# A change to a kernel

A Trainium2 kernel in raw Bass. Each change is traced through the code before it is run; then its result is given, and at the end why.

## The inputs

From the reference program:

~~~python
D_MODEL = 1024
BATCH = 1
SEQ = 256
DEPTH = 2
DEC_BATCH = 8
DEC_SEQ = 16
PAST_LEN = 256
CHUNK = 64
N_META = 16
HEAD_DIM = 64
N_HEADS_A = D_MODEL // (2 * HEAD_DIM)
N_HEADS_B = D_MODEL // (2 * HEAD_DIM)
N_KV_B = 2
GROUP_B = N_HEADS_B // N_KV_B
WINDOW = 128
WINDOW_CHUNKS = WINDOW // CHUNK
Q_BLOCK = 128
D_FF = 2816
N_EXPERTS = 8
TOP_K = 2
MOE_FF = 1408
EPS = 1e-6
NEG = -1e30
WIDTH_A = N_HEADS_A * HEAD_DIM
WIDTH_B = N_HEADS_B * HEAD_DIM
KV_WIDTH_B = N_KV_B * HEAD_DIM
OFF_QA = 0
OFF_KA = OFF_QA + WIDTH_A
OFF_VA = OFF_KA + WIDTH_A
OFF_FA = OFF_VA + WIDTH_A
OFF_QB = OFF_FA + N_HEADS_A
OFF_KB = OFF_QB + WIDTH_B
OFF_VB = OFF_KB + KV_WIDTH_B
IN_COLS = OFF_VB + KV_WIDTH_B
N_DENSE = (DEPTH + 1) // 2
N_MOE = DEPTH // 2
kernel_name = 'hybrid_fox_swa_stream_step'
_drawn_inputs = setup_inputs
def setup_inputs(seed: int = 0) -> dict:
    key = jax.random.key(seed)
    ks = jax.random.split(key, 28)
    f32 = jnp.float32
    def nrm(k, shape, scale=1.0):
        return jax.random.normal(k, shape, f32) * scale
    swa_rows = min(WINDOW, PAST_LEN)
    return {
        'x_prompt': nrm(ks[0], (BATCH, SEQ, D_MODEL)),
        'x_sample': nrm(ks[1], (DEC_BATCH, DEC_SEQ, D_MODEL)),
        'cache_fox_k': nrm(ks[2], (DEPTH, DEC_BATCH, PAST_LEN, N_HEADS_A, HEAD_DIM)),
        'cache_fox_v': nrm(ks[3], (DEPTH, DEC_BATCH, PAST_LEN, N_HEADS_A, HEAD_DIM)),
        'cache_fox_logf': jax.nn.log_sigmoid(2.0 + nrm(ks[4], (DEPTH, DEC_BATCH, PAST_LEN, N_HEADS_A))),
        'cache_swa_k': nrm(ks[5], (DEPTH, DEC_BATCH, swa_rows, N_KV_B, HEAD_DIM)),
        'cache_swa_v': nrm(ks[6], (DEPTH, DEC_BATCH, swa_rows, N_KV_B, HEAD_DIM)),
        'meta_tokens': nrm(ks[7], (N_META, D_MODEL)),
        'g_attn': 1.0 + nrm(ks[8], (DEPTH, D_MODEL), 0.05),
        'w_in': nrm(ks[9], (DEPTH, D_MODEL, IN_COLS), D_MODEL ** -0.5),
        'b_f': 2.0 + nrm(ks[10], (DEPTH, N_HEADS_A), 0.1),
        'qn_a': 1.0 + nrm(ks[11], (DEPTH, HEAD_DIM), 0.05),
        'kn_a': 1.0 + nrm(ks[12], (DEPTH, HEAD_DIM), 0.05),
        'qn_b': 1.0 + nrm(ks[13], (DEPTH, HEAD_DIM), 0.05),
        'kn_b': 1.0 + nrm(ks[14], (DEPTH, HEAD_DIM), 0.05),
        'sinks': nrm(ks[15], (DEPTH, N_HEADS_B)),
        'w_out': nrm(ks[16], (DEPTH, D_MODEL, D_MODEL), D_MODEL ** -0.5),
        'g_ffn': 1.0 + nrm(ks[17], (DEPTH, D_MODEL), 0.05),
        'w_gate': nrm(ks[18], (N_DENSE, D_MODEL, D_FF), D_MODEL ** -0.5),
        'w_up': nrm(ks[19], (N_DENSE, D_MODEL, D_FF), D_MODEL ** -0.5),
        'w_down': nrm(ks[20], (N_DENSE, D_FF, D_MODEL), D_FF ** -0.5),
        'w_router': nrm(ks[21], (N_MOE, D_MODEL, N_EXPERTS), D_MODEL ** -0.5),
        'b_router': nrm(ks[22], (N_MOE, N_EXPERTS), 0.01),
        'we_gate': nrm(ks[23], (N_MOE, N_EXPERTS, D_MODEL, MOE_FF), D_MODEL ** -0.5),
        'we_up': nrm(ks[24], (N_MOE, N_EXPERTS, D_MODEL, MOE_FF), D_MODEL ** -0.5),
        'we_down': nrm(ks[25], (N_MOE, N_EXPERTS, MOE_FF, D_MODEL), MOE_FF ** -0.5),
    }
def setup_inputs(seed=0):
    import zlib
    import numpy as np
    out = dict(_drawn_inputs(seed))
    spreads = {}
    factors = {'sinks': 2.748}
    for name, (base, spread) in spreads.items():
        noise = np.random.default_rng([zlib.crc32(name.encode()), seed]).standard_normal(out[name].shape)
        drawn = base * np.exp(spread * noise) if base else spread * noise
        out[name] = jnp.asarray(drawn.astype(out[name].dtype))
    for name, factor in factors.items():
        out[name] = (out[name] * factor).astype(out[name].dtype)
    return out
~~~

## The kernel

This version passes the check below. Parts that the changes do not touch are left out, as marked.

~~~python
from contextlib import ExitStack
import numpy as np
import concourse.bass as bass
from concourse import mybir
ALU = mybir.AluOpType
ACT = mybir.ActivationFunctionType
F32 = mybir.dt.float32
F32R = mybir.dt.float32r
U32 = mybir.dt.uint32
I32 = mybir.dt.int32
AX_X = mybir.AxisListType.X
P = 128
DEPTH = 2
D = 1024
KD = D // P
HD = 64
NMETA, SEQ = 16, 256
# ... lines 18 to 20 left out
T = TP + TSM
# ... lines 22 to 42 left out
NT = TM // P
# ... lines 44 to 58 left out
def shape_tables():
# ... lines 60 to 87 left out
    for j in range(NPAIR):
        lo, hi = -2.0 ** -(j + 1), -2.0 ** -(j + 5)
        negslope[:, j, 0] = lo
        negslope[:, j, 1] = hi
        negslope[:, j, 2] = np.where((p // 32) % 2 == 0, lo, hi)
        negslope[:, j, 3] = np.where(row_h == 0, lo, hi)
    bmask = (np.arange(TSM)[:, None] // TSEQ == np.arange(64)[None, :] // 2 % BS).astype(f)
    tri_strict = (p[:, None] < p[None, :]).astype(f)
    iota = np.broadcast_to(p[None, :], (P, P))
    first = np.broadcast_to((np.arange(E)[None, :] < np.arange(E)[:, None]).reshape(1, 64), (P, 64))
    tokid = (np.arange(NT) * P)[None, :] + p[:, None]
    parts = [("ident", ident), ("pm", pm), ("ones", np.ones((P, P))),
             ("mean", np.full((P, P), 1.0 / D)),
             ("negtri", negtri), ("newtri", newtri), ("cmask", cmask), ("mmask", mmask), ("smask", smask), ("dist", dist),
             ("negslope", negslope), ("bmask", bmask), ("tris", tri_strict), ("iota", iota), ("first", first),
             ("tokid", tokid), ("spare", TM + p)]
    off, cols, at = {}, [], 0
    for name, a in parts:
        a = np.asarray(a, f).reshape(P, -1)
        off[name] = (at, a.shape[1])
        cols.append(a)
        at += a.shape[1]
    return np.concatenate(cols, axis=1), off
_TABLES, TO = shape_tables()
NTAB = _TABLES.shape[1]
NTAB_ATT = TO["tris"][0]
NTAB_NORM = TO["negtri"][0]
def unit_plan():
    units = []
    for l in range(DEPTH):
        for pr in range(NPAIR):
            for kind in ("swa", "fox"):
                for s in range(2):
                    units.append(dict(l=l, kind=kind, pr=pr, what="sample", h2=0, s=s, rows=128,
                                      keys=384 if kind == "fox" else 256, d0=DS + 256 * s))
                units[-1]["last_sample"] = True
                if l < DEPTH - 1:
                    units.append(dict(l=l, kind=kind, pr=pr, what="meta", h2=0, q0=0, k0=0, rows=64, keys=NMETA, d0=DM,
                                      tiles=[(0, 0, NMETA)]))
# ... lines 127 to 132 stand in the diff
                    else:
                        units.append(dict(l=l, kind=kind, pr=pr, what="prompt", h2=h2, q0=144, k0=16, rows=128, keys=256,
                                          d0=DB, tiles=[(1, 0, P), (2, P, P)]))
                units[-1]["last"] = True
    g, of_kind = 0, dict(swa=0, fox=0)
    for n, u in enumerate(units):
        u["n"], u["g"], u["ki"] = n, g, of_kind[u["kind"]]
        of_kind[u["kind"]] += 1
        g += u.get("last", False)
# ... lines 142 to 147 stand in the diff
XNF = 4
CBODY = 6
LOOP0, LOOP1 = CBODY, 3 * CBODY
OUTS_PER_LAYER = 17
SQ_PER_LAYER = 2 * KD + NCOL
LAG = 4
VCOL, VHALF = H * HD + P + H, (H * HD + P + H) // 2
VWID, DWID, MGW = 2 * VCOL, FCH // 2 * P, KD // 2 * MB
WIDTH, AT = [], {}
for _l in range(DEPTH):
    AT["v", _l] = len(WIDTH)
    WIDTH += [VWID] * 4
    AT["col", _l] = len(WIDTH)
    WIDTH += [KD * P] * NCOL
    AT["wo", _l] = len(WIDTH)
    WIDTH += [KD * P] * KD
    if _l % 2 == 0:
        AT["gu"] = len(WIDTH)
        WIDTH += [KD * P] * (2 * FCH)
        AT["down"] = len(WIDTH)
        WIDTH += [DWID] * (2 * KD)
AT["moe"] = len(WIDTH)
MPRE = MRAW + SPL
MPER = 24
DOWN = [(0, 0), (2, 0), (0, 1), (1, 0), (1, 1), (2, 1), (3, 0), (3, 1)]
MWIDTH = [MGW] * 16 + [((MCH - MD0) if hf else MD0) * 256 for m, hf in DOWN]
WIDTH += MWIDTH + MWIDTH[:MPRE]
def build(nc, xT, params, w_vf, w_col, w_o, w_gu, w_d, w_egu, w_ed0, w_ed1, w_r, ck_fox, cv_fox, clf,
          ck_swa, cv_swa, tables, o_kfox, o_vfox, o_lf, o_kswa, o_vswa, o_y0, o_y1):
    with ExitStack() as ctx:
        def sb(name, shape, dt=F32):
            return ctx.enter_context(nc.sbuf_tensor(name, shape, dt))
        def sem(name):
            return ctx.enter_context(nc.semaphore(name))
        bank = [ctx.enter_context(nc.psum_tensor(f"bank{i}", [P, 512], F32)) for i in range(8)]
        c_rows = nc.dram_tensor("c_rows", [TM, D + E], F32).ap()
        nf_rows = nc.dram_tensor("nf_rows", [DEPTH, H, TP], F32).ap()
        nf_seqs = nc.dram_tensor("nf_seqs", [DEPTH, BS * H, 384], F32).ap()
        g_rows = nc.dram_tensor("g_rows", [TM, E], F32).ap()
# ... lines 187 to 191 left out
        def place(name, o, shape, dt=F32):
            n = int(np.prod(shape[1:]))
            assert o + n <= AREA, (name, o + n)
# ... lines 195 to 213 left out
        probT = sb("probT", [P, 3, 384])
# ... lines 215 to 219 left out
        aT, _ = place("aT", 0, [P, KD, T])
        (qk, qbd, v_tok, vb_tok, NFp, NFs, clf_sb, lbd, kc, vc, ksw, vsw, nf_pmt, osm) = ([None] * DEPTH for _ in range(14))
        for l in range(DEPTH):
# ... lines 223 to 225 left out
            v_tok[l], _o = place(f"v_tok{l}", _o, [P, 4, 512])
            vb_tok[l], _o = place(f"vb_tok{l}", _o, [P, 4, P])
# ... lines 228 to 248 left out
        ctk, _ = place("ctk", _o, [P, NT, D])
# ... lines 250 to 302 left out
        raw_copied, late_recip = sem("raw_copied"), sem("late_recip")
# ... lines 304 to 313 left out
        colroot_ready, colrecip_ready, col_done = sem("colroot_ready"), sem("colrecip_ready"), sem("col_done")
# ... lines 315 to 320 left out
        probT_done, probT_copied, av_done, y_copied = (sem(x) for x in (
            "probT_done", "probT_copied", "av_done", "y_copied"))
# ... lines 323 to 342 left out
        last_of_g = {u["g"]: u["n"] for u in UNITS if u.get("last")}
        last_sample_of_g = {u["g"]: u["n"] for u in UNITS if u.get("last_sample")}
        def pair_tile(g):
            return g % NG // 2 + (0 if g % 2 else NPAIR)
        after_sample = {u["n"]: u["g"] for u in UNITS if u.get("last_sample")}
        after_last = {u["n"]: u["g"] for u in UNITS if u.get("last")}
        def sink_col(u, t=None):
            x = 4 * u["pr"] + (2 if u["what"] == "meta" else 3 if u["what"] == "sample" else u["h2"])
# ... lines 351 to 381 left out
        def _(sp):
# ... lines 383 to 392 left out
            for l in range(DEPTH):
# ... lines 394 to 420 left out
                for m in range(RAW):
                    load(w_o[l, m], AT["wo", l] + m)
                sp.wait_ge(nf_stored, 32 * (l + 1))
                for pr in range(NPAIR):
                    prev = last_sample_of_g[max(l * NG + 2 * pr - 1, 0)]
                    if pr:
                        sp.wait_ge(scores_ready, prev + 1)
                        sp.dma_start(kc[l][:, :], ck_fox[l, pr]).then_inc(kc_loaded, 16)
                        sp.wait_ge(nf_added, UNITS[prev]["ki"] + 1)
                    for s in range(2):
                        rows = nf_seqs[l, 16 * pr + 8 * s:16 * pr + 8 * s + 8, :]
                        sp.dma_start(nf_smp[:, s, :], rows.unsqueeze(1).to_broadcast([8, TSEQ, 384])).then_inc(nfs_loaded, 16)
                    if pr:
                        sp.wait_ge(av_done, prev + 1)
                        sp.dma_start(vc[l][:, :], cv_fox[l, pr]).then_inc(vc_loaded, 16)
                        sp.wait_ge(nf_added, UNITS[last_of_g[l * NG + 2 * pr - 1]]["ki"] + 1)
                    sp.dma_start(nf_pmt[l][:, :], nf_rows[l, 2 * pr:2 * pr + 2, :].rearrange("(o h) t -> o (h t)", o=1)
                                 .to_broadcast([P, 2 * TP])).then_inc(nfp_loaded, 16)
                for m in range(RAW, KD):
                    load(w_o[l, m], AT["wo", l] + m)
# ... lines 441 to 451 left out
            def load_moe(src, m, it=None):
# ... lines 453 to 455 left out
                elif m < RAW:
# ... lines 457 to 465 left out
            sp.wait_ge(av_done, len(UNITS))
# ... lines 467 to 493 left out
        def _(pool):
# ... lines 495 to 503 left out
            for l in range(DEPTH):
# ... lines 505 to 513 left out
                for i, (t0, r) in enumerate(QT):
                    pool.dma_start(o_vfox[l, t0:t0 + r, :], v_tok[l][0:r, i, :]).then_inc(out_done, 16)
                    pool.dma_start(o_vswa[l, t0:t0 + r, :], vb_tok[l][0:r, i, :]).then_inc(out_done, 16)
# ... lines 517 to 525 left out
                def finish(x):
                    c = COLS[x]
                    pool.wait_ge(col_done, l * NCOL + x + 1)
                    if c < 4 or c > 8:
                        dst = qbd[l][:, c if c < 4 else c - 5, :].rearrange("p (b h q) -> p b h q", b=BS, h=2)
                        for h2 in range(2):
                            last = nc.gpsimd.tensor_copy(
                                dst[64 * h2:64 * h2 + 64, :, h2, :],
                                qk[l][64 * h2:64 * h2 + 64, c, TP:T].rearrange("p (b q) -> p b q", b=BS))
                        last.then_inc(qbd_ready, 1)
                    elif c < 8:
# ... lines 537 to 551 left out
                for j, u in enumerate(BY_LAYER[l]):
# ... lines 553 to 556 left out
                    elif j == 16:
# ... lines 558 to 618 left out
        def _(pe):
            mm = nc.tensor.matmul
            def mm3(out, aw, bw, start, stop):
                mm(out, aw[0], bw[0], start=start, stop=False)
                mm(out, aw[0], bw[1], start=False, stop=False)
                return mm(out, aw[1], bw[0], start=False, stop=stop)
            def keep_clock(b, p, n):
                pe.wait_ge(lo_ready, p + 1)
                for _ in range(n):
                    mm(bank[b][:, 0:T], WH[:, p % SPL, 0:P], WH[:, p % SPL, 0:T], start=True, stop=True)
# ... lines 629 to 642 left out
            def norm(l, w):
                pe.wait_ge(sq_used, l * SQ_PER_LAYER + (KD + NCOL) * w + KD)
                mm(bank[6][:, 0:T], mean, sqsum, start=True, stop=True).then_inc(mean_done, 1)
            def logits(k):
                pe.wait_ge(a_ready, k + 1)
                for i, (t0, r) in enumerate(TT):
                    last = mm(bank[3 + i][:, 0:E], aT[:, k, t0:t0 + r], wr[:, k, :], start=(k == 0), stop=(k == KD - 1))
                return last
            def scores(u):
                n, l, pr, rows, keys = u["n"], u["l"], u["pr"], u["rows"], u["keys"]
                S = bank[SB[n % 4]]
                fox = u["kind"] == "fox"
                qc, kk = (pr, 4 + pr) if fox else (9 + pr, 8)
                at = max(COLS.index(qc), COLS.index(kk))
                pe.wait_ge(col_done, l * NCOL + at + 1)
                if n >= 4:
                    pe.wait_ge(exp_ready, n - 3)
                if u["what"] == "prompt":
                    h0, q0, k0 = 64 * u["h2"], u["q0"], u["k0"]
                    last = mm(S[0:rows, 0:keys], qk[l][h0:h0 + 64, qc, q0:q0 + rows], qk[l][h0:h0 + 64, kk, k0:k0 + keys],
                              start=True, stop=True)
                elif u["what"] == "meta":
                    for h2 in range(2):
                        h0 = 64 * h2
                        last = mm(S[32 * h2:32 * h2 + 32, 0:keys], qk[l][h0:h0 + 64, qc, 0:32], qk[l][h0:h0 + 64, kk, 0:keys],
                                  start=True, stop=True)
                else:
                    s = u["s"]
                    past = PAST if fox else 128
                    d = pr if fox else 4 + pr
                    if fox:
                        pe.wait_ge(kc_loaded, 16 * (l * NPAIR + pr + 1))
                    else:
                        pe.wait_ge(swc_loaded, 32 * (l + 1))
                    pe.wait_ge(qbd_ready, l * 8 + sum(c < 4 or c > 8 for c in COLS[:COLS.index(qc) + 1]))
                    mm(S[:, past:past + P], qbd[l][:, d, 128 * s:128 * s + 128], qk[l][:, kk, TP:T], start=True, stop=True)
                    for b4 in range(4):
                        b = 4 * s + b4
                        keysT = kc[l][:, 256 * b:256 * b + 256] if fox else ksw[l][:, 128 * b:128 * b + 128]
                        last = mm(S[32 * b4:32 * b4 + 32, 0:past], qbd[l][:, d, 32 * b:32 * b + 32], keysT,
                                  start=True, stop=True, tile_position=(0, 32 * b4))
                last.then_inc(scores_ready, 1)
            def transposes(u, fill):
                n, rows, keys = u["n"], u["rows"], u["keys"]
                if n >= 2:
                    pe.wait_ge(probT_copied, n - 1)
                if fill:
                    keep_clock(2 if n % 2 else 3, AT["wo", u["l"]], fill)
                pe.wait_ge(norm_ready, n + 1)
                PT = bank[2 if n % 2 else 3]
                tiles = u["tiles"] if u["what"] != "sample" else [(None, c, P) for c in range(0, keys, P)]
                for i, (_, c, w) in enumerate(tiles):
                    last = nc.tensor.transpose(PT[0:w, P * i:P * i + rows], prob[0:rows, n % 4, c:c + w],
                                               ident[0:rows, 0:rows])
                last.then_inc(probT_done, 1)
            def av(u):
                n, l, pr, rows, keys = u["n"], u["l"], u["pr"], u["rows"], u["keys"]
                fox = u["kind"] == "fox"
                pe.wait_ge(probT_copied, n + 1)
                if u["g"] and u["g"] != UNITS[n - 1]["g"]:
                    pe.wait_ge(s_copied, u["g"])
                if u["g"] and UNITS[n - 1].get("last_sample"):
                    pe.wait_ge(y_copied, u["g"])
                pT = probT[:, n % 3, :]
                values = v_tok[l] if fox else vb_tok[l]
                c0 = 128 * pr if fox else 0
                if u["what"] != "sample":
                    for h2 in ((0, 1) if u["what"] == "meta" else (u["h2"],)):
                        h0, cols, x0 = 64 * h2, rows, 0
                        if u["what"] == "meta":
                            cols, x0 = NMETA, 32 * h2
                        for i, (t, _, w) in enumerate(u["tiles"]):
                            last = mm(bank[0][h0:h0 + 64, u["q0"]:u["q0"] + cols],
                                      values[0:w, t, c0 + h0:c0 + h0 + 64], pT[0:w, P * i + x0:P * i + x0 + cols],
                                      start=(i == 0), stop=(i == len(u["tiles"]) - 1))
                else:
                    s = u["s"]
                    nk = 3 if fox else 2
                    if fox:
                        pe.wait_ge(vc_loaded, 16 * (l * NPAIR + pr + 1))
                    mm(bank[1][:, 128 * s:128 * s + 128], pT[:, P * (nk - 1):P * nk], values[:, 3, c0:c0 + 128],
                       start=True, stop=False)
                    for i in range(nk - 1):
                        for b4 in range(4):
                            b = 4 * s + b4
                            vals = vc[l][:, (2 * b + i) * 128:(2 * b + i) * 128 + 128] if fox else vsw[l][:, 128 * b:128 * b + 128]
                            last = mm(bank[1][32 * b4:32 * b4 + 32, 128 * s:128 * s + 128],
# ... lines 730 to 735 stand in the diff
                    last = nc.tensor.transpose(bank[1][:, 256 + 128 * s:256 + 128 * s + 128], osm[l][:, 128 * s:128 * s + 128], ident)
                last.then_inc(osT_done, 1)
            pe.wait_ge(ones_ready, 1)
            for x in range(20):
                last = mm(bank[7][:, 0:T], WL[:, SPL - 1, 0:P], WL[:, SPL - 1, 0:T], start=True, stop=True)
            last.then_inc(clock_kept, 1)
            for l in range(DEPTH):
                if l == 0:
                    wh, wl = piece(0, 2)
                    for k in range(2):
                        if k:
                            split(0)
                        else:
                            pe.wait_ge(half_lo, 1)
                        act_split(0, k)
                        for x, (t0, r) in enumerate(QT):
                            t1 = max(t0, min(t0, T - P)) + P
                            for w, (c0, c1) in enumerate(((0, VHALF), (VHALF, VCOL))):
                                last = mm3(bank[x + 4 * w][:, 0:c1 - c0], act_parts(0, k, t0, t1),
                                           (wh[:, k, c0:c1], wl[:, k, c0:c1]), k == 0, False)
                    last.then_inc(piece_done, 1)
                for i in range(l == 0, 4):
                    p = AT["v", l] + i
                    split(p)
                    wh, wl = piece(p, 2)
                    act_split(2 * l, 2 * i)
                    act_split(2 * l, 2 * i + 1)
                    if l == 0 and i == 3:
                        pe.wait_ge(tab0_loaded, 16)
                        pe.wait_ge(tab_loaded, 16)
                    for x, (t0, r) in enumerate(QT):
                        t1 = max(t0, min(t0, T - P)) + P
                        for w, (c0, c1) in enumerate(((0, VHALF), (VHALF, VCOL))):
                            if l and i == 0 and w:
                                pe.wait_ge(h_added2, KD * l - 3 + x)
                            for k in range(2):
                                last = mm3(bank[x + 4 * w][:, 0:c1 - c0], act_parts(l, 2 * i + k, t0, t1),
                                           (wh[:, k, c0:c1], wl[:, k, c0:c1]), i + k == 0, i + k == 4)
                        if i == 3 and x == 0:
                            pe.wait_ge(sq_used, l * SQ_PER_LAYER + KD)
                            for y, (s0, _) in enumerate(QT):
                                col = mm(bank[0][:, 400 + E * y:400 + E * y + E], sqsum[:, s0:s0 + P], mean[:, 0:E], start=True, stop=True)
                            col.then_inc(mean_done, 1)
                    last.then_inc(piece_done, 1)
                def forget_sums():
                    pe.wait_ge(logf_ready, l + 1)
                    pe.wait_ge(va_copied, 4 * (l + 1))
                    for i, (t0, r) in enumerate(QT[:3]):
                        last = mm(bank[6][0:H, 0:TP], lf[0:r, i, :], negtri[0:r, TRI - t0:TRI - t0 + TP], start=(i == 0), stop=(i == 2))
                    last.then_inc(nf_done, 1)
                    pe.wait_ge(clf_loaded, 16 * (l + 1))
                    pe.wait_ge(lbd_ready, l + 1)
                    for c in range(2):
                        mm(bank[7][0:64, 0:PAST], clf_sb[l][:, c, :], negtri[:, TRI - P * c:TRI - P * c + PAST], start=(c == 0), stop=(c == 1))
                    for c in range(2):
                        mm(bank[7][0:64, PAST:384], clf_sb[l][:, c, :], negones, start=(c == 0), stop=False)
                    mm(bank[7][0:64, PAST:384], lbd[l][:, :], newtri, start=False, stop=True).then_inc(nf_done, 1)
                def head_mean(x):
                    i = l * SQ_PER_LAYER + KD + x
                    pe.wait_ge(sqe_ready, l * NCOL + x + 1)
                    if x >= 2:
                        pe.wait_ge(colroot_ready, l * NCOL + x - 1)
                    elif x == 0:
                        pe.wait_ge(vb_copied, 4 * (l + 1))
                    mm(bank[mean_bank(x)][:, 0:T], pm, sq[:, i % 2, :], start=True, stop=True).then_inc(sq_used, 1)
                units = BY_LAYER[l]
                NU, u0 = len(units), units[0]["n"]
                for x in range(NCOL):
                    if x == NCOL - 1:
                        pe.wait_ge(nf_copied, 2 * (l + 1))
                        scores(units[0])
                        scores(units[1])
                    if x < 4:
                        pe.wait_ge(va_copied, 4 * l + x + 1)
                    else:
                        pe.wait_ge(col_done, l * NCOL + x - 3)
                    all_features(l, bank[x % 4], AT["col", l] + x)
                    if x == 0:
                        pe.wait_ge(vb_copied, 4 * l + 3)
                        norm(l, 0)
                    if x:
                        head_mean(x - 1)
                    if x == XNF:
                        pe.wait_ge(em_ready, l + 1)
# ... lines 820 to 849 stand in the diff
                    if m >= 2:
                        pe.wait_ge(h_added, l * KD + m - 1)
                    all_features(l, bank[m % 2], AT["wo", l] + m, t0=0 if l < DEPTH - 1 else NMETA)
                    if m and l == DEPTH - 1:
                        logits(m - 1)
                if l % 2 == 0:
                    def chunk(c, it=None):
                        if c >= 2:
                            pe.wait_ge(us_ready, count(c - 1, it, CBODY))
                        for w in range(2):
                            if it is None and c == 0:
                                pe.wait_ge(h_added, (l + 1) * KD - 1 + w)
                            all_features(1, bank[2 * (c % 2) + w], AT["gu"] + 2 * c + w, it, 2 * CBODY,
                                         2 * l + 1 if it is None and c + w == 0 else None)
                            if it is None and c + w == 0:
                                norm(l, 1)
                    for c in range(LOOP0):
                        chunk(c)
                    with pe.Fori(0, (LOOP1 - LOOP0) // CBODY) as i:
                        for c in range(LOOP0, LOOP0 + CBODY):
                            chunk(c, i)
                    for c in range(LOOP1, FCH):
                        chunk(c)
                    for m in range(KD):
                        if m >= 4:
                            pe.wait_ge(h_added2, m - 3)
                        for hf in range(2):
                            p = AT["down"] + 2 * m + hf
                            split(p)
                            wh, wl = piece(p, FCH // 2)
                            for c in range(FCH // 2):
                                if m == 0 and c == 0:
                                    pe.wait_ge(hid_ready, FCH - 1 if hf else FCH // 2)
                                elif m == 0 and hf and c == FCH // 2 - 1:
                                    pe.wait_ge(hid_ready, FCH)
                                o = (hf * (FCH // 2) + c) * T
                                last = mm3(bank[4 + m % 4][:, 0:T], (wh[:, c, :], wl[:, c, :]),
                                           (hidH[:, o:o + T], hidL[:, o:o + T]),
                                           hf + c == 0, hf == 1 and c == FCH // 2 - 1)
                            last.then_inc(piece_done, 1)
            def mean_of(part, first):
                for i, (t0, r) in enumerate(TT):
                    last = mm(bank[SUMB[i]][:, 0:E], part[:, t0:t0 + r], mean[:, 0:E], start=first, stop=not first)
                return last
            def rows_of(i, hf):
# ... lines 895 to 897 left out
                elif i == 1:
                    pe.wait_ge(root_ready, 2 * DEPTH + NT - 1)
                elif i == 2:
# ... lines 901 to 917 left out
            for i in range(NT):
                for j in range(i + 1):
                    last = mm(bank[2][:, 64 + E * i:64 + E * i + E], tris if i == j else ones, mem[:, j, :], start=(j == 0), stop=(j == i))
            last.then_inc(pos_done, 1)
            for i in range(NT):
                last = mm(bank[3][0:1, 0:E], ones[:, 0:1], mem[:, i, :], start=(i == 0), stop=(i == NT - 1))
# ... lines 924 to 932 left out
            def find_slots(n, also=None):
                for e in range(E):
                    pe.wait_ge(oneh_ready, n + (e + 1))
                    F = bank[5][:, 0:2] if e == 0 else bank[3][:, 2 * e:2 * e + 2]
                    for i in range(NT):
                        last = mm(F, onehot[:, e % 2, P * i:P * i + P], slot_of[:, i, e, :], start=(i == 0), stop=(i == NT - 1))
# ... lines 939 to 941 left out
            def h_rows(x):
# ... lines 943 to 945 left out
                elif x == 4:
                    pe.wait_ge(sidx_ready, 2)
                elif x == 5:
# ... lines 949 to 955 left out
            keep_clock(4, AT["moe"], 12)
# ... lines 957 to 1018 left out
        def _(act):
# ... lines 1020 to 1024 left out
            def norm_square(l, w, k):
                if w:
                    act.wait_ge(h_added, l * KD + k + 1)
                elif l:
# ... lines 1029 to 1051 left out
            for l in range(DEPTH):
# ... lines 1053 to 1060 left out
                for i, (t0, r) in enumerate(QT):
                    A(v_tok[l][0:r, i, 0:VHALF], bank[i][0:r, 0:VHALF], ACT.Copy, scale=rsc[0:r, i, 0:1]).then_inc(va_copied, 1)
# ... lines 1063 to 1067 left out
                def head_root(x):
# ... lines 1069 to 1071 left out
                    A(rt[:, x % 2, :], bank[mean_bank(x)][:, 0:T], ACT.Sqrt).then_inc(colroot_ready, 1)
                for x in range(NCOL):
                    act.wait_ge(piece_done, AT["col", l] + x + 1)
                    square(l * SQ_PER_LAYER + KD + x, bank[x % 4][:, 0:T])
                    if x >= NCOL - 2:
                        A(qk[l][:, COLS[x], :], bank[x % 4][:, 0:T], ACT.Copy).then_inc(raw_copied, 1)
# ... lines 1078 to 1082 left out
                def exps(u):
# ... lines 1084 to 1088 left out
                    if u["kind"] == "swa":
# ... lines 1090 to 1092 left out
                def copy_T(u):
                    n, rows, keys = u["n"], u["rows"], u["keys"]
                    act.wait_ge(probT_done, n + 1)
                    if n >= 3:
                        act.wait_ge(av_done, n - 2)
                    PT = bank[2 if n % 2 else 3]
                    if keys < P:
                        last = A(probT[0:keys, n % 3, 0:rows], PT[0:keys, 0:rows], ACT.Copy)
                    else:
                        w = -(-keys // P) * P
                        last = A(probT[:, n % 3, 0:w], PT[:, 0:w], ACT.Copy)
                    last.then_inc(probT_copied, 1)
                def copy_samples(g):
                    act.wait_ge(av_done, last_sample_of_g[g] + 1)
                    A(osm[l][:, :], bank[1][:, 0:256], ACT.Copy).then_inc(osm_copied, 1)
                def take_samples(g):
                    act.wait_ge(osT_done, g + 1)
                    smp = bank[1][:, 256:512].rearrange("p (b h q) -> p b h q", b=BS, h=2)
                    for h2 in range(2):
                        last = A(aH[l][64 * h2:64 * h2 + 64, pair_tile(g), TP:T].rearrange("p (b q) -> p b q", b=BS),
                                 smp[64 * h2:64 * h2 + 64, :, h2, :], ACT.Copy)
                    last.then_inc(sH_ready, 1)
                def take_prompt(g):
                    act.wait_ge(av_done, last_of_g[g] + 1)
                    t0 = 0 if l < DEPTH - 1 else NMETA
                    A(aH[l][:, pair_tile(g), t0:TP], bank[0][:, t0:TP], ACT.Copy).then_inc(yH_ready, 1)
                units = BY_LAYER[l]
                NU, u0 = len(units), units[0]["n"]
                for i in range(NU + LAG + 2):
                    if i == 2:
                        split_high(AT["col", l] + NCOL - 1 + SPL)
                    if LAG <= i < NU + LAG:
                        copy_T(units[i - LAG])
                    if i < NU:
                        exps(units[i])
                    for ago, of, do in ((LAG + 2, after_sample, copy_samples), (LAG + 4, after_sample, take_samples),
                                        (LAG + 1, after_last, take_prompt)):
                        if i >= ago and u0 + i - ago in of:
                            do(of[u0 + i - ago])
                if l == DEPTH - 1:
                    A(rtc[:, 0, 0:1], eps_col[:, 0:1], ACT.Sqrt)
                for m in range(KD):
                    if AT["wo", l] + m + SPL < len(WIDTH):
                        split_high(AT["wo", l] + m + SPL)
# ... lines 1137 to 1245 left out
        def _(dve):
# ... lines 1247 to 1270 left out
            for l in range(DEPTH):
# ... lines 1272 to 1285 left out
                for i, (t0, r) in enumerate(QT):
# ... lines 1287 to 1289 left out
                    V.tensor_scalar(v_tok[l][0:r, i, VHALF:], bank[4 + i][0:r, 0:rest], by, None, ALU.mult)
                    V.tensor_scalar(vb_tok[l][0:r, i, :], bank[4 + i][0:r, rest:rest + P], by, None, ALU.mult).then_inc(vb_copied, 1)
# ... lines 1292 to 1301 left out
                def column(x):
# ... lines 1303 to 1310 left out
                    dve.wait_ge(colroot_ready, i + 1)
# ... lines 1312 to 1315 left out
                    V.scalar_tensor_tensor(qk[l][:, c, :], bank[x % 4][:, 0:T], g, rs[:, x % 2, :],
                                           ALU.mult, ALU.mult).then_inc(col_done, 1)
                def late_column(x, half):
                    t0, t1 = half * (T // 2), (half + 1) * (T // 2)
                    if half == 0:
                        dve.wait_ge(colroot_ready, l * NCOL + x + 1)
                        dve.wait_ge(raw_copied, 2 * l + x - (NCOL - 3))
# ... lines 1323 to 1332 left out
                    if half:
                        last.then_inc(col_done, 1)
# ... lines 1335 to 1343 left out
                def add_bias(u):
# ... lines 1345 to 1347 left out
                    if u["kind"] == "fox":
                        if u["what"] == "meta":
                            dve.wait_ge(nfp_loaded, 16 * (u["l"] * NPAIR + u["pr"] + 1))
# ... lines 1351 to 1354 left out
                        if u["what"] == "prompt":
                            dve.wait_ge(nfp_loaded, 16 * (u["l"] * NPAIR + u["pr"] + 1))
                            nf = nf_pmt[l][0:rows, u["h2"] * TP:u["h2"] * TP + keys]
                        else:
                            dve.wait_ge(nfs_loaded, 32 * (u["l"] * NPAIR + u["pr"] + 1))
                            nf = nf_smp[:, u["s"], :]
                        V.tensor_tensor(S[0:rows, 0:keys], S[0:rows, 0:keys], nf, ALU.add).then_inc(nf_added, 1)
                    else:
                        col = 2 if u["what"] == "meta" else 3 if u["what"] == "sample" else u["h2"]
                        V.scalar_tensor_tensor(S[0:rows, 0:keys], dist[0:rows, u["d0"]:u["d0"] + keys],
                                               negslope[0:rows, u["pr"], col:col + 1], S[0:rows, 0:keys],
                                               ALU.mult, ALU.add).then_inc(biased, 1)
                def add_mask(u):
# ... lines 1368 to 1371 left out
                    m = dict(prompt=cmask, meta=mmask[0:rows, :], sample=smask[:, u.get("s", 0), :])[u["what"]]
                    V.tensor_tensor(S[0:rows, keys - w:keys], S[0:rows, keys - w:keys], m, ALU.add).then_inc(biased, 1)
                def row_max(u):
# ... lines 1375 to 1377 left out
                    if u["kind"] == "fox":
# ... lines 1379 to 1393 left out
                def reciprocal(u):
                    n, rows = u["n"], u["rows"]
                    x = 8 if u["kind"] == "fox" else 20
                    if u["kind"] == "fox":
# ... lines 1398 to 1402 left out
                def take_samples(g):
                    dve.wait_ge(sH_ready, g + 1)
                    smp = bank[1][:, 256:512].rearrange("p (b h q) -> p b h q", b=BS, h=2)
                    for h2 in range(2):
                        hs = slice(64 * h2, 64 * h2 + 64)
                        last = V.tensor_tensor(aL[l][hs, pair_tile(g), TP:T].rearrange("p (b q) -> p b q", b=BS), smp[hs, :, h2, :],
# ... lines 1409 to 1411 left out
                def take_prompt(g):
                    dve.wait_ge(yH_ready, g + 1)
                    t0 = 0 if l < DEPTH - 1 else NMETA
                    V.tensor_tensor(aL[l][:, pair_tile(g), t0:TP], bank[0][:, t0:TP], aH[l][:, pair_tile(g), t0:TP].bitcast(F32),
                                    ALU.subtract).then_inc(y_copied, 1)
                units = BY_LAYER[l]
                NU, u0 = len(units), units[0]["n"]
                for i in range(NU + LAG + 2):
                    new, old = (units[i] if i < NU else None), (units[i - 2] if 2 <= i < NU + 2 else None)
# ... lines 1421 to 1424 left out
                    if new:
                        add_bias(new)
                    if old and old["kind"] == "swa":
                        add_sink(old)
                    if old and old["kind"] == "fox":
                        reciprocal(old)
                    if new and new["kind"] == "fox":
                        add_mask(new)
                    if new:
                        row_max(new)
                    if old and old["kind"] == "swa":
                        reciprocal(old)
                    if new and new["kind"] == "swa":
                        max_with_sink(new)
                    for ago, of, do in ((LAG + 5, after_sample, take_samples), (LAG + 1, after_last, take_prompt)):
                        if i >= ago and u0 + i - ago in of:
                            do(of[u0 + i - ago])
                if l == DEPTH - 1:
                    dve.wait_ge(out_done, 16 * DEPTH * OUTS_PER_LAYER)
                for m in range(KD):
                    p = AT["wo", l] + m
# ... lines 1446 to 1501 left out
            steps = [0]
            def step(ins):
                steps[0] += 1
                ins.then_inc(route, 1)
                dve.wait_ge(route, steps[0])
# ... lines 1507 to 1515 left out
            steps[0] = NT
# ... lines 1517 to 1636 left out
def kernel(**inputs):
# ... lines 1638 to 1641 left out
    def tiles(w):
# ... lines 1643 to 1645 left out
    params, vf, col, wo = [], [], [], []
    p = np.arange(P)
    sinks = x["sinks"]
    for l in range(DEPTH):
# ... lines 1650 to 1652 left out
        vf.append(np.stack([tiles(w648[2 * P * i:2 * P * i + 2 * P]) for i in range(4)]))
        pair_cols = [np.r_[HD * j:HD * j + HD, HD * (4 + j):HD * (4 + j) + HD] for j in range(NPAIR)]
        heads = [tiles(q_a[:, P * i:P * i + P]) for i in range(4)] + [tiles(k_a[:, P * i:P * i + P]) for i in range(4)]
        heads += [tiles(k_b)] + [tiles(q_b[:, pc]) for pc in pair_cols]
        col.append(np.stack([heads[i] for i in COLS]))
        rows = np.concatenate([np.arange(A)] + [A + pc for pc in pair_cols])
        w_o = x["w_out"][l][rows]
        wo.append(np.stack([tiles(w_o[:, P * m:P * m + P]) for m in range(KD)]))
# ... lines 1661 to 1668 left out
        params.append(np.concatenate(cols, axis=1))
    gu = np.stack([tiles(x[n][0][:, P * i:P * i + P]) for i in range(FCH) for n in ("w_gate", "w_up")])
    wd = np.stack([tiles(x["w_down"][0][FF // 2 * hf:FF // 2 * (hf + 1), P * m:P * m + P]) for m in range(KD)
# ... lines 1672 to 1682 left out
    arrays = {
        "xT": c(tok.T.reshape(KD, P, T).transpose(1, 0, 2)), "params": np.stack(params),
        "w_vf": np.stack(vf), "w_col": np.stack(col), "w_o": np.stack(wo), "w_gu": gu, "w_d": wd,
        "w_egu": egu, "w_ed0": ed0, "w_ed1": ed1, "w_r": tiles(x["w_router"][0]),
# ... lines 1687 to 1690 left out
    for name, a in arrays.items():
        arrays[name] = c(a)
        args[name] = nc.dram_tensor(name, a.shape, mybir.dt.from_np(a.dtype), kind="ExternalInput").ap()
    outs = {"o_kfox": (DEPTH, NPAIR, P, T), "o_vfox": (DEPTH, T, A), "o_lf": (DEPTH, T, H), "o_kswa": (DEPTH, P, T),
            "o_vswa": (DEPTH, T, P), "o_y0": (TM + P, D // 2), "o_y1": (TM + P, D // 2)}
    for name, shape in outs.items():
        args[name] = nc.dram_tensor(name, shape, F32, kind="ExternalOutput").ap()
# ... lines 1698 to 1706 left out
    def prompt(a):
# ... lines 1708 to 1710 left out
    return (c(y[:SEQ][None]), c(y[SEQ:].reshape(BS, TSEQ, D)), prompt(kf), prompt(vf_o), prompt(lf),
            c(ks[:, None, TP - W:TP]), c(vs[:, None, TP - W:TP]), sample(kf), sample(vf_o), sample(lf),
            sample(ks), sample(vs))
~~~

## The check

Each version is built for the chip and then run in the instruction-level simulator with its race detector on. The run must end, and the outputs must be finite and agree with the reference within bounds. A version can fail by a data race, a semaphore race, a deadlock, NaN or inf, wrong values, a read of memory that it has not written, or a refusal by the build. The simulator fills memory that was never written with NaN and refuses most reads of bytes that still belong to an earlier tile. The race detector takes semaphore waits and drains, with what follows from them, as order. Queue order serves between TensorE's matmuls and transposes, except in the row-tile case below; on another engine it does not order a compute instruction's write after an earlier compute instruction's read, whatever the distance. It also counts as data races, when nothing orders them, two engines on one PSUM bank and 32-partition quadrant, reads included; two matmuls from different row tiles of one tiling mode into one bank and quadrant; and two Pool instructions in which different Q7 cores both read or both write the same 16 partitions, the cores being counted from each operand's start partition. A wait on an engine's compute instruction covers its earlier compute instructions. Most reads of SBUF or PSUM bytes last written under another tensor's name are refused, padding included.

## Change 1, to the kernel above

~~~diff
--- before.py
+++ after.py
@@ -127,6 +127,7 @@
                 for h2 in range(2):
                     units.append(dict(l=l, kind=kind, pr=pr, what="prompt", h2=h2, q0=16, k0=0, rows=128, keys=144, d0=DA,
                                       tiles=[(1, 16, P), (0, 0, NMETA)]))
+                for h2 in range(2):
                     if kind == "fox":
                         units.append(dict(l=l, kind=kind, pr=pr, what="prompt", h2=h2, q0=144, k0=0, rows=128, keys=TP,
                                           tiles=[(1, 16, P), (2, 144, P), (0, 0, NMETA)]))
@@ -142,6 +143,14 @@
     return units
 UNITS = unit_plan()
 BY_LAYER = [[u for u in UNITS if u["l"] == l] for l in range(DEPTH)]
+def pairs_of(units):
+    out = []
+    for u in units:
+        if out and u["what"] == out[-1][0]["what"] and u["what"] != "meta" and len(out[-1]) < 2:
+            out[-1].append(u)
+        else:
+            out.append([u])
+    return out
 NG = 2 * NPAIR
 NCOL = NPAIR * 3 + 1
 COLS = [8, 9, 0, 4, 10, 1, 5, 11, 2, 6, 12, 3, 7]
@@ -730,6 +739,23 @@
                                       pT[:, P * i + 32 * b4:P * i + 32 * b4 + 32], vals,
                                       start=False, stop=(i == nk - 2), tile_position=(0, 32 * b4))
                 last.then_inc(av_done, 1)
+            def av_heads(us):
+                n, l, pr = us[1]["n"], us[1]["l"], us[1]["pr"]
+                fox = us[1]["kind"] == "fox"
+                pe.wait_ge(probT_copied, n + 1)
+                if UNITS[n - 2].get("last_sample"):
+                    pe.wait_ge(y_copied, us[1]["g"])
+                values = v_tok[l] if fox else vb_tok[l]
+                nt = len(us[1]["tiles"])
+                for i in range(nt):
+                    for u in us:
+                        h0, rows = 64 * u["h2"], u["rows"]
+                        t, _, w = u["tiles"][i]
+                        c = (128 * pr if fox else 0) + h0
+                        last = mm(bank[0][h0:h0 + 64, u["q0"]:u["q0"] + rows], values[0:w, t, c:c + 64],
+                                  probT[0:w, u["n"] % 3, P * i:P * i + rows], start=(i == 0), stop=(i == nt - 1))
+                        if i == nt - 1:
+                            last.then_inc(av_done, 1)
             def samples_T(g):
                 pe.wait_ge(osm_copied, g + 1)
                 for s in range(2):
@@ -820,30 +846,46 @@
                         forget_sums()
                 if l == 0:
                     pe.wait_ge(tab2_loaded, 32)
-                for i in range(2, NU + LAG + 1):
-                    if i == 2:
-                        pe.wait_ge(colroot_ready, l * NCOL + NCOL - 2)
-                    elif i == 3:
-                        pe.wait_ge(colroot_ready, l * NCOL + NCOL - 1)
-                    elif i == LAG:
-                        pe.wait_ge(raw_copied, 2 * l + 1)
-                        keep_clock(3, AT["wo", l], 20)
-                    elif i == LAG + 1:
-                        pe.wait_ge(col_done, l * NCOL + NCOL - 2)
-                        pe.wait_ge(colroot_ready, (l + 1) * NCOL)
-                    elif i == LAG + 3:
-                        pe.wait_ge(raw_copied, 2 * l + 2)
-                    if i < NU:
-                        scores(units[i])
-                    if i == 2:
-                        pe.wait_ge(col_done, l * NCOL + NCOL - 3)
-                        head_mean(NCOL - 1)
-                    if LAG <= i < NU + LAG:
-                        transposes(units[i - LAG], 4 if LAG < i <= 3 * LAG else 0)
-                    if i >= LAG + 1:
-                        av(units[i - LAG - 1])
-                    if u0 + i - LAG - 3 in after_sample and i >= LAG + 3:
-                        samples_T(after_sample[u0 + i - LAG - 3])
+                steps = pairs_of(units)
+                turned, valued, due = 0, 0, []
+                for k in range(1, len(steps) + 4):
+                    new = steps[k] if k < len(steps) else []
+                    for u in new:
+                        i = u["n"] - u0
+                        if i == 2:
+                            pe.wait_ge(colroot_ready, l * NCOL + NCOL - 2)
+                        elif i == 3:
+                            pe.wait_ge(colroot_ready, l * NCOL + NCOL - 1)
+                        scores(u)
+                        if i == 2:
+                            pe.wait_ge(col_done, l * NCOL + NCOL - 3)
+                            head_mean(NCOL - 1)
+                    upto = new[-1]["n"] - u0 - LAG + 1 if new else NU
+                    ready = turned
+                    while turned < upto:
+                        if turned == 0:
+                            pe.wait_ge(raw_copied, 2 * l + 1)
+                            keep_clock(3, AT["wo", l], 20)
+                        elif turned == 1:
+                            pe.wait_ge(col_done, l * NCOL + NCOL - 2)
+                        transposes(units[turned], 4 if 0 < turned <= 2 * LAG else 0)
+                        turned += 1
+                    for g in due:
+                        samples_T(g)
+                    due = []
+                    while valued < len(steps) and steps[valued][-1]["n"] - u0 < ready:
+                        us = steps[valued]
+                        if valued == 0:
+                            pe.wait_ge(colroot_ready, (l + 1) * NCOL)
+                            pe.wait_ge(raw_copied, 2 * l + 2)
+                        if us[0]["what"] == "prompt":
+                            av_heads(us)
+                        else:
+                            for u in us:
+                                av(u)
+                        if us[-1]["n"] in after_sample:
+                            due.append(after_sample[us[-1]["n"]])
+                        valued += 1
                 pe.wait_ge(y_copied, (l + 1) * NG)
                 pe.wait_ge(s_copied, (l + 1) * NG)
                 for m in range(KD):
~~~

### Trace

1. The hunks.
 - `unit_plan`: each group now lists prompt unit A for both heads, then B for both, where it was A, B per head. Counts per group do not change.
 - `pairs_of`: new, groups up to two neighbouring units of one `what`, with a meta unit alone.
 - `av_heads`: writes bank 0, partitions 0-63 and 64-127, reads `probT` slots `n % 3`, waits `probT_copied` and `y_copied`, increments `av_done` once per unit.
 - The PE unit loop is rebuilt over steps. It moves the waits on `colroot_ready`, `raw_copied`, `col_done`, and the order of `scores`, `transposes`, `av`, `samples_T`.

2. Unit numbers. In layer 0 a group is samples 2, meta 1, prompts 4: 7 units. Eight groups give NU = 56. `pairs_of` gives [s,s],[m],[p,p],[p,p] per group, 32 steps. Group 0 is [0,1],[2],[3,4],[5,6]; group 7 is [49,50],[51],[52,53],[54,55], at steps 28 to 31. In layer 1 a group is 6 units in 3 steps, NU = 48. No pair crosses a group, since the prompts end in a full pair and a sample follows.

3. Accumulation in `av_heads`. Does interleaving two open groups in bank 0 lose a partial sum? The Trainium skill's PSUM page says a first matmul clears bits over the bank in the quadrants it writes, and groups in different quadrants are independent. Output `bank[0][h0:h0 + 64, ...]` puts head 0 in quadrants 0-1 and head 1 in quadrants 2-3. Operands start at partition 0 for both K = 128 and K = 16, as in `av`. Columns are 16:144 or 144:272, inside the bank. The sums are kept.

4. Guards in `av_heads`. `probT_copied >= n + 1` for the second unit covers the first. In layer 1 the first prompt pair follows the last sample, and `UNITS[n - 2].get("last_sample")` with n the second unit finds it, so `y_copied` is waited. In layer 0 the meta unit goes through `av`, whose `UNITS[n - 1]` test holds it. Bank 0 is not overwritten before `take_prompt` has read it.

5. Moved waits. Transpose 0 (bank 3) still has `raw_copied >= 2 * l + 1`; transpose 1 (bank 2, column 10) has `col_done >= l * NCOL + NCOL - 2`. The avs write banks 1 and 0, and `valued == 0` waits for the last column root and the last raw copy first. The definitions of `SB` and `mean_bank` are left out; scores 2 and 3 keep their own waits before them.

6. The slot chain, stated in numbers. `transposes(n)` waits `probT_copied >= n - 1`, so copies 0..n-2 must exist. ACT's `copy_T(m)` for m >= 3 waits `av_done >= m - 2`. With m = n - 2, transpose t cannot start until t - 4 avs are done. PE issues in program order, so those avs must stand before transpose t in PE's stream.

7. First trips, layer 0.
 - k=1: scores 2, upto -1.
 - k=2: scores 3,4, upto 1, transpose 0.
 - k=3: scores 5,6, upto 3, transposes 1,2; ready 1, no av.
 - k=4: scores 7,8, transposes 3,4; ready 3, av 0,1,2.
 - k=5: scores 9, transpose 5; ready 5, av 3,4 (total 5).
 - k=6: scores 10,11, transposes 6,7; ready 6, and 6 < 6 fails, so none.
 - k=7: scores 12,13, transposes 8,9. Transpose 9 needs 5 avs and 5 are issued. Then ready 8 gives av 5,6 (total 7).
 - k=8: transposes 10,11. Transpose 11 needs 7 and has 7. Then av 7,8,9 (total 10).
 The pattern repeats every 4 steps and 7 units, with zero slack at k=7 and k=8.

8. ACT cross-waits in the middle. `copy_samples(1)` stands at ACT step 14 and waits av 8. PE reaches av 8 at k=8 after transpose 11, which needs copy 9 (ACT step 13) and exps 11. `take_samples(1)` at ACT step 16 waits `samples_T(1)`, issued at k=9 behind scores 16 and transpose 12, which need exps 12. `take_prompt(0)` at ACT step 11 waits av 6, behind transpose 9, which needs copy 7, done earlier in that same step. Each wait there is met.

9. Tail of layer 0. k=30: last score is 53, upto = 53 - 4 + 1 = 50. k=31: scores 54,55, upto = 52, transposes 50,51, `ready` = 50. The valued loop takes [47,48], since 48 < 50; then [49,50] is tested as 50 < 50 and fails. Avs issued: units 0..48, 49 in all, agreeing with 7 + 6·7 from k=7.

10. k=32: `new` is empty, so `upto = NU` = 56, and `while turned < upto` runs transposes 52, 53, 54, 55 before any av of that trip. Is the chain of step 6 still met?
 - Transpose 52 needs 48 avs: met.
 - Transpose 53 waits `probT_copied >= 52`, copy 51, needing `av_done >= 49`: met exactly.
 - Transpose 54 waits `probT_copied >= 53`, that is copy 52. ACT's `copy_T(52)` waits `av_done >= 50`, which is av 49.
 Av 49 lies in the valued loop behind transposes 54 and 55 on PE. Only PE increments `av_done`. PE waits for ACT, and ACT for PE, for ever.

11. Could something else release it? `probT_copied` is incremented only by `copy_T` in order, and ACT cannot skip its wait. No timing alters the counts. The old loop issued av(i-5) right after transpose(i-4), so at transpose 54 avs 0..52 were already issued; it never met this.

12. Layer 1, briefly: after k=23 transposes reach 44, with `ready` 42 and 42 avs issued. k=24 then runs transposes 44..47; the last needs 43 local avs, and 42 are issued, so it would stall too.

13. Weighing. Bank 0 accumulation, slot reuse and moved column guards hold on the printed lines. The drain trip of layer 0 holds a circular wait between PE (transpose 54) and ACT (copy 52) that is certain on every schedule. The forecast is a deadlock.

Verdict before the run: it deadlocks (chance of passing: 3 in 100).

### Result

The version deadlocked.

~~~text
DeadlockException: Deadlock detected!
simulate(): machine quiescent with 19 timeline(s) still parked — deadlock:
  core 0 I-1142: parked on SemWait { wait: SyncWait { sync_type: semaphore, id: 166, ant_name: Some("sq_ready"), wait_mode: sem_ge_imm, wait_value: Some(23), wait_reg: None }, receive_overhead_ns: 8 }
  core 0 I-198: parked on SemWait { wait: SyncWait { sync_type: semaphore, id: 113, ant_name: Some("lo_ready"), wait_mode: sem_ge_imm, wait_value: Some(21), wait_reg: None }, receive_overhead_ns: 0 }
  core 0 I-3007: parked on SemWait { wait: SyncWait { sync_type: semaphore, id: 194, ant_name: Some("probT_copied"), wait_mode: sem_ge_imm, wait_value: Some(53), wait_reg: None }, receive_overhead_ns: 12 }
  core 0 I-7598: parked on SemWait { wait: SyncWait { sync_type: semaphore, id: 195, ant_name: Some("av_done"), wait_mode: sem_ge_imm, wait_value: Some(50), wait_reg: None }, receive_overhead_ns: 8 }
  core 0 I-9550: parked on SemWait { wait: SyncWait { sync_type: semaphore, id: 204, ant_name: Some("sH_ready"), wait_mode: sem_ge_imm, wait_value: Some(8), wait_reg: None }, receive_overhead_ns: 7 }
[cut]
~~~

## Trying a fix

Step 10 found it: I-3007, waiting for `probT_copied` 53, fits transpose 54, and I-7598, waiting for `av_done` 50, fits `copy_T(52)`. `upto = NU` sets it off. A repair must turn at most two units per drain trip; step 12's layer 1 stall shares that line.

~~~diff
--- before.py
+++ after.py
@@ -861,5 +861,5 @@
                             pe.wait_ge(col_done, l * NCOL + NCOL - 3)
                             head_mean(NCOL - 1)
-                    upto = new[-1]["n"] - u0 - LAG + 1 if new else NU
+                    upto = new[-1]["n"] - u0 - LAG + 1 if new else min(NU, turned + 2)
                     ready = turned
                     while turned < upto:
~~~

Layer 0 drains as transposes 52, 53, then avs 49 to 51; transposes 54, 55, `samples_T(7)`, avs 52, 53; then avs 54, 55. Layer 1 reaches 44, 46 and 48 local avs, while transpose 47 needs 43. Four drain trips suffice for both. The remaining risk is layer 1, which the run never reached: its first trips issue two scores before the moved column waits, past left-out bank tables. That weighs little. Chance of passing: 88 in 100.

The patched version passed the check.

The passing run confirms that both layers now drain, and it bears out layer 1's first trips, which the forecast left open over left-out lines; it was not run on a chip. The patch cures the fault and keeps `pairs_of` and `av_heads`. It gives up only the burst of four transposes in the drain. "A repair must turn at most two units" is too strong: issuing the avs earlier in that trip could also break the cycle. No other place needs mending.

## Why change 1 failed

The rule comes from the code: transpose t needs t-4 avs ahead of it in PE's program, as step 6 derives from the waits in `transposes` and `copy_T`. Before the change, each trip issued at most one transpose and then at most one av, that of the previous unit, in the drain as well.

A chip would hang too: these are real semaphore waits on in-order queues, and the Trainium skill's page on debugging hangs names unsatisfiable waits as a cause.

The trace in hindsight. The forecast was right. Step 10 decided it, using the chain from step 6 and the count from step 9.

Recounting step 7 gives the same av totals: 3 at k=4, 5 at k=5, 7 at k=7 and 10 at k=8.

Step 12's second stall also recounts, though no run reached it. The patched version does not have it, since transposes 44 and 45 go first, and 44 local avs then stand issued.

Step 5 left `SB` and `mean_bank` open because their lines are left out. The patched version keeps that part unchanged, which settles it for the simulator.

To carry over. When a software pipeline's loop is regrouped, run the drain trips by hand as well as the steady state. For each producer issued in a batch, count the consumers already ahead of it in that engine's program against the slot-reuse wait on the other engine.
